# A change to a kernel

A Trainium2 kernel in Tile. Each change is traced through the code before it is run; then its result is given, and at the end why.

## The inputs

From the reference program:

~~~python
D_MODEL = 1024
BATCH = 1
SEQ = 1024
DEPTH = 1
ATT_GROUPS = ((128, 1), (512, 4), (2048, 16))
ATT_HEADS_PER_GROUP = 8
ATT_HEAD_DIM = 64
N_ATT_HEADS = len(ATT_GROUPS) * ATT_HEADS_PER_GROUP
ATT_QKV = N_ATT_HEADS * ATT_HEAD_DIM
ATT_WIDTH = ATT_HEADS_PER_GROUP * ATT_HEAD_DIM
ALIBI_MAX_EXP = 8.0
NEG_INF = -1e30
HGRN_EXPAND = 128
HGRN_HEADS = D_MODEL // HGRN_EXPAND
HGRN_KEY = HGRN_EXPAND
HGRN_VAL = D_MODEL // HGRN_HEADS
HGRN_FDIM = HGRN_HEADS * HGRN_KEY
HGRN_WIDTH = HGRN_HEADS * HGRN_VAL
HGRN_CHUNK = 64
D_FF = ((8 * D_MODEL + 3 * 256 - 1) // (3 * 256)) * 256
DEEPNORM_ALPHA = (2.0 * DEPTH) ** 0.25
DEEPNORM_BETA = (8.0 * DEPTH) ** -0.25
LN_EPS = 1e-5
RMS_EPS = 1e-6
IN_SPLITS = (ATT_QKV, ATT_QKV, ATT_QKV,
             HGRN_FDIM, HGRN_FDIM, HGRN_FDIM,
             HGRN_WIDTH, HGRN_WIDTH,
             D_MODEL, D_MODEL)
IN_COL_SCALE = (1.0, 1.0, DEEPNORM_BETA, 1.0, 1.0, 1.0, DEEPNORM_BETA, 1.0, 1.0, 1.0)
def setup_inputs(seed: int = 0) -> dict:
    key = jax.random.key(seed)
    ks = jax.random.split(key, 20)
    f32 = jnp.float32
    def nrm(k, shape, scale):
        return jax.random.normal(k, shape, f32) * scale
    x = nrm(ks[0], (BATCH, SEQ, D_MODEL), 1.0)
    ln_in_g = 1.0 + nrm(ks[1], (D_MODEL,), 0.02)
    ln_in_b = nrm(ks[2], (D_MODEL,), 0.02)
    piece_keys = jax.random.split(ks[3], len(IN_SPLITS))
    w_in = jnp.concatenate(
        [nrm(pk, (DEPTH, D_MODEL, c), (D_MODEL ** -0.5) * sc)
         for pk, c, sc in zip(piece_keys, IN_SPLITS, IN_COL_SCALE)], axis=-1)
    hgrn_lb = nrm(ks[4], (2, DEPTH + 1, HGRN_FDIM), 0.1)
    hgrn_norm_g = 1.0 + nrm(ks[5], (DEPTH, HGRN_VAL), 0.02)
    w_att_up = nrm(ks[6], (DEPTH, ATT_WIDTH, D_MODEL), ATT_WIDTH ** -0.5)
    w_hgrn_up = nrm(ks[7], (DEPTH, HGRN_WIDTH, D_MODEL), HGRN_WIDTH ** -0.5)
    w_o = nrm(ks[8], (DEPTH, D_MODEL, D_MODEL), (D_MODEL ** -0.5) * DEEPNORM_BETA)
    ln1_g = 1.0 + nrm(ks[9], (DEPTH, D_MODEL), 0.02)
    ln1_b = nrm(ks[10], (DEPTH, D_MODEL), 0.02)
    w_ffn_in = nrm(ks[11], (DEPTH, D_MODEL, 2 * D_FF), (D_MODEL ** -0.5) * DEEPNORM_BETA)
    w_ffn_out = nrm(ks[12], (DEPTH, D_FF, D_MODEL), (D_FF ** -0.5) * DEEPNORM_BETA)
    ln2_g = 1.0 + nrm(ks[13], (DEPTH, D_MODEL), 0.02)
    ln2_b = nrm(ks[14], (DEPTH, D_MODEL), 0.02)
    return {"x": x, "ln_in_g": ln_in_g, "ln_in_b": ln_in_b, "w_in": w_in,
            "hgrn_lb": hgrn_lb, "hgrn_norm_g": hgrn_norm_g,
            "w_att_up": w_att_up, "w_hgrn_up": w_hgrn_up, "w_o": w_o,
            "ln1_g": ln1_g, "ln1_b": ln1_b, "w_ffn_in": w_ffn_in, "w_ffn_out": w_ffn_out,
            "ln2_g": ln2_g, "ln2_b": ln2_b}
def setup_inputs(seed=0):
    import zlib
    import numpy as np
    out = dict(_drawn_inputs(seed))
    spreads = {}
    factors = {'hgrn_lb': 8.0,
     'hgrn_norm_g': 23.431,
     'ln1_g': 7.75,
     'ln1_b': 7.914,
     'ln2_g': 20.715,
     'ln2_b': 21.707,
     'w_att_up': 4.952}
    for name, (base, spread) in spreads.items():
        noise = np.random.default_rng([zlib.crc32(name.encode()), seed]).standard_normal(out[name].shape)
        drawn = base * np.exp(spread * noise) if base else spread * noise
        out[name] = __import__('jax').numpy.asarray(drawn.astype(out[name].dtype))
    for name, factor in factors.items():
        out[name] = (out[name] * factor).astype(out[name].dtype)
    return out
~~~

## The kernel

This version passes the check below. Parts that the changes do not touch are left out, as marked.

~~~python
import math
from contextlib import ExitStack, contextmanager
import numpy as np
import concourse.bass as bass
import concourse.tile as tile
from concourse import mybir
from concourse._compat import with_exitstack
F32 = mybir.dt.float32
F32R = mybir.dt.float32r
I32 = mybir.dt.int32
AF = mybir.ActivationFunctionType
OP = mybir.AluOpType
# ... lines 13 to 15 left out
D = 1024
T = 1024
KT = D // 128
HALF = 512
# ... lines 20 to 22 left out
NJ = NF // 2
FS = [j + NJ * z for j in range(NJ) for z in range(2)]
# ... lines 25 to 34 left out
def make_tables():
# ... lines 36 to 38 left out
    for tau in range(4):
# ... lines 40 to 42 left out
        parts.append(t)
# ... lines 44 to 48 left out
    parts.append(m.reshape(128, 64))
    c = np.arange(256)
    rel = 64 + p[:, None] - c[None]
    parts.append(np.where(np.abs(rel) <= 64, -np.abs(rel), NEG).astype(np.float32))
    c = np.arange(192)
    for h in range(2):
        s = 128 * h + 4 * u + i
        rel = s[:, None] - (c[None] + 64 * h)
        parts.append(np.where(np.abs(rel) <= 64, -4 * np.abs(rel), NEG).astype(np.float32))
    c = np.arange(128)
    for h in range(2):
        e, il = i // 2, i % 2
        rel = 32 * h + u[:, None] - (c % 64)[None]
        same = il[:, None] == (c // 64)[None]
        parts.append(np.where(same, -16 * np.abs(rel), NEG).astype(np.float32))
    half = p // 64
    parts.append(((p[:, None] <= p[None]) | (half[:, None] > half[None])).astype(np.float32))
    parts.append(((p % 64)[:, None] >= np.arange(64)[None]).astype(np.float32))
    return np.ascontiguousarray(np.concatenate(parts, axis=1), dtype=np.float32)
# ... lines 68 to 73 stand in the diff
                 w_o, ln1_g, ln1_b, w_ffn_in, w_ffn_out, ln2_g, ln2_b, tabs, out, dbg=None):
        self.tc, self.nc, self.ctx = tc, tc.nc, ctx
        self.x = x[0]
        self.ln = {"in": (ln_in_g, ln_in_b), "1": (ln1_g[0], ln1_b[0]), "2": (ln2_g[0], ln2_b[0])}
        self.w_in, self.lbw, self.ng = w_in[0], hgrn_lb, hgrn_norm_g[0]
        self.wa, self.wr, self.wo = w_att_up[0], w_hgrn_up[0], w_o[0]
        self.wfi, self.wfo, self.tabs, self.out = w_ffn_in[0], w_ffn_out[0], tabs, out[0]
        self.dbg = dbg or {}
        nc = self.nc
        self.npj = 0
        self.psum = ctx.enter_context(tc.tile_pool(name="psum", bufs=1, space=PSUM))
        self.cst = ctx.enter_context(tc.tile_pool(name="cst", bufs=1))
        self.tiny = ctx.enter_context(tc.tile_pool(name="tiny", bufs=1))
        self.pad(self.cst, CST_PAD)
        self.wpool = self.pool("wp", "right")
        self.wp = self.wpool.__enter__()
        dram = ctx.enter_context(tc.tile_pool(name="dram", bufs=1, space=DRAM))
        def scratch(name, n):
            if name in self.dbg:
                return [self.dbg[name][i] for i in range(n)]
            return [dram.tile([128, 1024], F32, name=f"{name}{i}") for i in range(n)]
        self.att_d = scratch("att", 4)
        self.rec_d = scratch("rec", 8)
        self.tg_d = scratch("tg", 16)
        self.ah_d = scratch("ah", 8)
        self.n1_d = scratch("n1", 8)
        self.ahs_d = scratch("ahs", 8)
        self.hg_d = [{n: dram.tile([128, T], F32, name=f"hg{h}{n}") for n in ("t0", "t1", "q", "v", "g")}
                     for h in range(8)]
        self.at_d = [{(k, g): dram.tile([128, T], F32, name=f"at{j}{k}{g}") for k in "qkv" for g in range(3)}
                     for j in range(4)]
        self.td = [dram.tile([128, 4, HALF], F32, name=f"td{i}") for i in range(3)]
        self.gd = {n: [[dram.tile([128, HALF], F32, name=f"g{n}{z}{j}") for z in zs] for j in range(NJ)]
                   for n, zs in (("a11", "f"), ("a12", "f"), ("s2", "f"), ("s1", "hl"), ("s3", "hl"), ("s4", "hl"))}
        self.gd["a22"] = [dram.tile([128, NJ, HALF], F32, name=f"ga22{z}") for z in "hl"]
        self.consts()
# ... lines 110 to 112 left out
    def ps_pj(self, i=None):
        if i is None:
            self.npj += 1
            i = self.npj
        return self.psum.tile([128, HALF], F32, tag=f"pj{i % 4}", name="pj", bufs=1)
    def ps_sd(self):
        return self.psum.tile([128, HALF], F32, tag="sd", name="sd", bufs=4)
    def consts(self):
# ... lines 121 to 123 left out
        def rest():
            nc.scalar.dma_start(tb[:, 128:192], self.tabs[:, 640:704])
            nc.scalar.dma_start(tb[:, 192:384], self.tabs[:, 1600:TABW])
        self.rest = rest
# ... lines 128 to 139 left out
    def columns(self, pool):
# ... lines 141 to 143 left out
        for name, src, n in (("gin", self.ln["in"][0], 8), ("bin", self.ln["in"][1], 8), ("g1", self.ln["1"][0], 8),
                             ("b1", self.ln["1"][1], 8), ("lb", self.lbw, 32), ("ng", self.ng, 1)):
            nc.scalar.dma_start(rows[r:r + n, :], bass.AP(tensor=src.tensor, offset=src.offset, ap=[[128, n], [1, 128]]))
            at[name] = r
            r += n
        ps = self.ps_sd()
# ... lines 150 to 153 left out
        self.col = {n: a[:, at[n]:at[n] + 8] for n in ("gin", "bin", "g1", "b1")}
        self.lbraw, self.ngraw = b[:, 0:32], b[:, 32:33]
    def vec_bcast(self, pool, src, name):
        t = pool.tile([128, D], F32, name=name)
        self.nc.scalar.dma_start(t, bass.AP(tensor=src.tensor, offset=src.offset, ap=[[0, 128], [1, D]]))
# ... lines 159 to 169 left out
    def split(self, hi, lo, src, eng_hi="act", eng_lo="pool"):
        nc = self.nc
        if eng_hi == "act":
            nc.scalar.copy(hi, src)
        else:
            nc.vector.tensor_copy(hi, src)
        e = nc.gpsimd if eng_lo == "pool" else nc.vector
        e.tensor_sub(lo, src, hi.bitcast(F32))
    def granules(self, pool=None, bufs=4):
        p = pool or self.wp
        return [p.tile([128, 4, 128], F32R, name=n, tag=n, bufs=bufs) for n in ("w_hi", "w_lo")]
    def weights(self, w, r0, nk, c0, pool=None, bufs=2):
# ... lines 182 to 185 left out
        for k0 in range(0, nk, 4):
            hi, lo = self.granules(pool)
            self.split(hi, lo, raw[:, k0:k0 + 4, :])
            out += [(hi[:, k, :], lo[:, k, :]) for k in range(4)]
        return out
    def mm3(self, ps, whi, wlo, xhi, xlo, first, last, **kw):
        nc = self.nc
        nc.tensor.matmul(ps, whi, xhi, start=first, stop=False, **kw)
        nc.tensor.matmul(ps, whi, xlo, start=False, stop=False, **kw)
        nc.tensor.matmul(ps, wlo, xhi, start=False, stop=last, **kw)
    def project(self, w, nk, c0, xhi, xlo, evac):
        self.project_many([(w, nk, c0, evac, self.weights(w, 0, nk, c0))], xhi, xlo)
    def project_many(self, jobs, xhi, xlo):
        for h in range(2):
            s = slice(HALF * h, HALF * (h + 1))
            for _, nk, _, evac, ws in jobs:
                ps = self.ps_pj()
                for k, (hi, lo) in enumerate(ws):
                    self.mm3(ps, hi, lo, xhi[:, k, s], xlo[:, k, s], k == 0, k == nk - 1)
                with self.tc.high_priority(offset=self.evac_ahead):
                    evac(h, ps)
# ... lines 207 to 210 left out
    def transposed(self, pool, n, q, g, b, v=None, bufs=2, on_act=(1, 3, 6)):
        nc = self.nc
        ps = self.ps_sd()
# ... lines 214 to 226 left out
    def phase0(self, pool):
        nc, kept, rest = self.nc, [], []
        def hold(n):
            t = pool.tile([128, D], F32, name=n, tag="xt", bufs=7)
            return t, [t[:, HALF * i:HALF * (i + 1)].rearrange("p (k c) -> p k c", k=4) for i in range(2)]
        xs = []
        def load():
            tt = len(xs)
            if tt < 8:
                xs.append(hold("xt"))
                for h in range(2 if tt == 0 else 1):
                    s = slice(HALF * h, HALF * (h + 1)) if tt == 0 else slice(0, D)
                    nc.sync.dma_start(xs[tt][0][:, s], self.x[128 * tt:128 * (tt + 1), s])
        for tt in range(8):
            for _ in range(4 if tt == 0 else 1):
# ... lines 242 to 246 left out
            if tt == 1:
                self.rest()
# ... lines 249 to 252 left out
            def put(name, v, c=c):
                hi, lo = self.xb[name]
                self.split(hi[:, :, c], lo[:, :, c], v, eng_lo="dve")
            if tt < 4:
                v = [self.half3("v11"), self.half3("v21") if tt == 0 else
                     pool.tile([128, 4, 128], F32, name=f"v21{tt}")]
                kept.append(v)
# ... lines 260 to 307 left out
    def plain(self, dst, g=0, kind="v"):
        nc = self.nc
        def evac(l, ps, add):
            t = self.evh()
            o, s = self.order_dst(t, g, kind), self.order_src(ps, g, kind)
            if add is None:
                nc.scalar.copy(o, s)
            else:
                nc.vector.tensor_tensor(o, self.order_src(add, g, kind), s, OP.add)
            nc.sync.dma_start(dst[:, HALF * l:HALF * (l + 1)], t)
        return evac
    def tanhs(self, dst):
        nc = self.nc
        def evac(l, ps, add):
            t = self.evh()
            if add is not None:
                nc.vector.tensor_add(t, add, ps)
            nc.scalar.activation(t, ps if add is None else t, AF.Tanh, scale=0.5)
            nc.sync.dma_start(dst[:, HALF * l:HALF * (l + 1)], t)
        return evac
    def silu2(self, dst):
        nc = self.nc
        def evac(l, ps, add):
            t, x = self.evh(), ps
            if add is not None:
                x = add
                nc.vector.tensor_add(x, add, ps)
            nc.scalar.activation(t, x, AF.Tanh, scale=0.5)
            nc.vector.scalar_tensor_tensor(t, t, 1.0, x, op0=OP.add, op1=OP.mult)
            nc.sync.dma_start(dst[:, HALF * l:HALF * (l + 1)], t)
# ... lines 338 to 357 left out
    def block(self, n, g, name):
# ... lines 359 to 362 left out
    def stream(self, tiles):
# ... lines 364 to 366 left out
        after = {6: "a11", 7: "a21", 3: "a12", 4: "a22"}
        A = [{b: self.block(0, g, b) for b in ("a11", "a12", "a21", "a22")} for g in range(2)]
# ... lines 369 to 372 left out
        def sums(i):
# ... lines 374 to 377 left out
            with early(n):
                if p == 6:
                    a["s1"] = self.blk.tile([128, 4, 128], F32, name="ws1", tag=f"s1{g}", bufs=1)
                    nc.vector.tensor_add(a["s1"], a["a21"], a["a22"])
                    nc.gpsimd.tensor_sub(a["a21"], a["a11"], a["a21"])
                    nc.vector.tensor_sub(a["a11"], a["s1"], a["a11"])
                    a["s3"], a["s2"] = a["a21"], a["a11"]
                elif p == 3:
                    nc.vector.tensor_sub(a["a12"], a["a12"], a["s2"])
                    a["s4"] = a["a12"]
        def prep(i):
            if i >= len(seq):
                return
            n, g, p = seq[i]
            with early(n):
                ready[i] = self.granules()
                self.split(*ready[i], A[g][self.PRODUCTS[p][0]])
            if p in after and 4 * n + 4 < len(tiles):
                A[g][after[p]] = self.block(n + 1, g, after[p])
        def bank(n, g, b):
            return self.ps_pj(2 * g + (n + b) % 2)
        def keep(ps, tag):
            t = self.ws.tile([128, HALF], F32, name="wkeep", tag=tag, bufs=1)
            nc.scalar.copy(t, ps)
            return t
        for i in range(3):
            prep(i)
        for i, (n, g, p) in enumerate(seq):
# ... lines 406 to 417 left out
            hi, lo = ready.pop(i)
            xhi, xlo = self.xb[self.PRODUCTS[p][1]]
            for k in range(4):
                self.mm3(ps, hi[:, k, :], lo[:, k, :], xhi[:, k, :], xlo[:, k, :], p in (1, 2, 5) and k == 0, k == 3,
                         skip_group_check=True)
# ... lines 423 to 485 left out
    FAR = [(s, 128, s, 0) for s in (2, 3, 4, 5, 8)] + [(2, 640, 5, 640), (3, 640, 8, 640), (4, 640, 9, 0)]
# ... lines 487 to 489 left out
    def att_far(self, j, qk):
# ... lines 491 to 503 left out
        def P2(r, hd):
            s1, _, s, o = self.FAR[2 * r + hd]
# ... lines 506 to 539 left out
        for r in range(4):
            for hd in range(2):
                s1, _, s2, _ = self.FAR[2 * r + hd]
# ... lines 543 to 612 left out
        ps = self.ps_sd()
# ... lines 614 to 629 left out
    def att_near(self, j, pre):
# ... lines 631 to 675 left out
        V = self.turned(v.rearrange("p (k d) -> p k d", k=8), lambda kt: v[:, 128 * kt:128 * kt + 128])
# ... lines 677 to 694 left out
        def tile(tt, hd):
            return P[tt // 2][:, hd, tt % 2, :]
# ... lines 697 to 718 left out
        for n, (kt, o, c0, c1, t, p0) in enumerate(todo):
            for hd in range(2):
                first, last = id(o) not in begun, all(id(z[1]) != id(o) for z in todo[n + 1:])
# ... lines 722 to 762 left out
    def hgrn_dir(self, h, d, st):
# ... lines 764 to 767 left out
        A = st["fa"][:, HALF * d:HALF * d + HALF].rearrange("p (c i) -> p c i", i=64)
# ... lines 769 to 812 left out
    def hgrn_states(self, st, d, kT, vT):
        nc, dec = self.nc, st["dec", d]
        S = self.slot(6 + d, "hS", (8, 128))
# ... lines 816 to 836 left out
    def hgrn_scores(self, st, b):
        nc = self.nc
        px = self.ps_sd().rearrange("p (k c) -> p k c", k=4)
        py = self.ps_sd()[:, :256].rearrange("p (k c) -> p k c", k=4)
# ... lines 841 to 854 left out
        nc.scalar.copy(am[N_, :, F_], self.amx[N_, :, F_])
        nc.scalar.copy(am[F_, :, N_], self.amx[F_, :, N_])
        return am
    def hgrn_out(self, st, b, am, vT, S):
        nc = self.nc
        po = self.ps_sd().rearrange("p (k c) -> p k c", k=4)
        for jj in range(4):
            c = 4 * b + jj
            terms = [(am[:, jj, :], vT[:, c, :])]
            if c > 0:
                terms.append((st["qd", 0][:, c, :], S[0][:, c, :]))
            if c < 7:
                terms.append((st["qd", 1][:, c, :], S[1][:, c, :]))
            for n, (l, r) in enumerate(terms):
# ... lines 869 to 877 left out
    def hgrn_side(self, h, st):
# ... lines 879 to 881 left out
        for d in range(2):
            for _ in self.hgrn_dir(h, d, st):
                yield 1
            if d == 0:
                yield 1
        sg = self.fetch(8, "hg", self.hg_d[h]["g"])
        yield 1
        vT = self.turned(v.rearrange("p (k d) -> p k d", k=8), lambda c: v[:, 128 * c:128 * c + 128])
        k0 = self.hgrn_keys(st, 0)
        yield 3
        S = {0: self.hgrn_states(st, 0, k0, vT)}
        k1 = self.hgrn_keys(st, 1)
        yield 3
        S[1] = self.hgrn_states(st, 1, k1, vT)
        yield 3
        am = [self.hgrn_scores(st, b) for b in range(2)]
        yield -2
        on = [self.hgrn_out(st, b, am[b], vT, S) for b in range(2)]
        yield 2
        for b in range(2):
            pt = self.ps_sd()
# ... lines 903 to 909 left out
    def load_split(self, pool, src, hi, lo):
        raw = pool.tile([128, T], F32, name="st_raw", tag="st", bufs=4)
        self.nc.sync.dma_start(raw, src)
        self.split(hi, lo, raw)
    def phase1(self):
        tiles, units = self.tiles()
        blkpool, wspool, xpool = (self.pool(n, "right") for n in ("blk", "ws1", "xT"))
        self.blk, self.ws, xp = (z.__enter__() for z in (blkpool, wspool, xpool))
        self.xb = {n: [xp.tile([128, 4, HALF], F32R, name=f"x{n}{z}") for z in ("hi", "lo")]
# ... lines 919 to 925 left out
        with self.pool("p0") as p0:
            norm = self.phase0(p0)
            for _ in range(4):
                next(norm)
            for _ in range(2):
                next(work)
            for _ in norm:
# ... lines 933 to 936 left out
        for k in work:
            there = k or there
            if now:
                wait -= 1
                if wait <= 0:
                    w = next(now, None)
# ... lines 943 to 946 left out
            if units and there >= units[0][0]:
                n, i, fetch, rest = units[0]
                if free and pre is None:
                    pre = fetch(i)
                if now is None:
                    now, wait, free = rest(i, pre), 1, False
                    pre, units = None, units[1:]
            elif not units and not now:
# ... lines 955 to 962 left out
                elif late % 3 == 2:
                    next(rs, None)
# ... lines 965 to 971 left out
    def wo_chunk(self, hl, c, eng_lo="pool"):
        nc, wp = self.nc, self.wp
        hi, lo = hl
# ... lines 975 to 977 left out
        self.split(hi[:, :, s], lo[:, :, s], raw, eng_lo=eng_lo)
    def phase2(self):
        nc = self.nc
        gc, bc = self.col["g1"], self.col["b1"]
        with ExitStack() as es:
            self.wrpool = self.pool("wr", "right")
            self.wraw = self.wrpool.__enter__()
            self.wspool = self.pool("ws", "right")
            self.ws = self.wspool.__enter__()
# ... lines 987 to 993 left out
            m1 = mp.tile([128, KT, HALF], F32, name="mT1")
            def mrow(k, h):
                return m1[:, k, :] if h else m0[k // 2][:, k % 2, :]
# ... lines 997 to 1001 left out
            for d in range(8):
                t = tgate(d)
                def evac(h, ps, d=d, t=t):
                    s = slice(HALF * h, HALF * (h + 1))
                    nc.vector.scalar_tensor_tensor(mrow(d, h), t[:, s], 1.0, ps, op0=OP.add, op1=OP.mult)
                self.load_split(sp, self.rec_d[d], self.rh[:, d, :], self.rl[:, d, :])
                self.project(self.wa, 4, 128 * d, self.ah, self.al, evac)
            wo = [[mp.tile([128, KT, HALF], F32R, name=f"wo0{n}") for n in ("hi", "lo")]]
            for d in range(8):
                t = tgate(8 + d)
                def evac(h, ps, d=d, t=t):
                    s = slice(HALF * h, HALF * (h + 1))
                    nc.vector.scalar_tensor_tensor(t[:, s], t[:, s], 1.0, ps, op0=OP.add, op1=OP.mult)
                    nc.vector.tensor_add(mrow(d, h), mrow(d, h), t[:, s])
                self.project(self.wr, KT, 128 * d, self.rh, self.rl, evac)
# ... lines 1017 to 1022 left out
            self.xb = {n: [hp.tile([128, 4, HALF], F32R, name=f"x{n}{z}") for z in ("hi", "lo")]
                       for n in ("t1", "b11", "b21", "t2")}
            wop = es.enter_context(self.pool("wop"))
            wo.append([wop.tile([128, KT, HALF], F32R, name=f"wo1{n}") for n in ("hi", "lo")])
            for c in range(4, 8):
                self.wo_chunk(wo[1], c, "dve")
# ... lines 1029 to 1035 stand in the diff
                for k0 in (0, 4):
                    mh, ml = self.granules()
                    tk = slice(128 * (t % 4), 128 * (t % 4) + 128)
                    if t < 4:
                        for k in (0, 2):
                            self.split(mh[:, k:k + 2, :], ml[:, k:k + 2, :], m0[(k0 + k) // 2][:, :, tk],
                                       eng_lo="dve" if t == 0 and k0 else "pool")
                    else:
                        self.split(mh, ml, m1[:, k0:k0 + 4, tk])
                    ms[t] += [(mh[:, k, :], ml[:, k, :]) for k in range(4)]
            def half(t, hh):
                ps, y = self.ps_pj(), Y[t]
                for k, (mh, ml) in enumerate(ms[t]):
                    whi, wlo = (z[:, k, :] for z in wo[hh])
                    self.mm3(ps, mh, ml, whi, wlo, k == 0, k == KT - 1)
# ... lines 1051 to 1055 left out
            def norm(t):
                y, st = Y[t], MV.pop(t)
                mv = self.tiny.tile([128, 4], F32, name="mv1", tag="bnmv", bufs=3)
                nc.vector.bn_aggr(mv[:, 0:2], st)
                nc.vector.tensor_scalar(mv[:, 2:3], mv[:, 1:2], LN_EPS, None, op0=OP.add)
                nc.gpsimd.tensor_tensor(mv[:, 2:3], mv[:, 2:3], self.mhalf[:, 0:1], OP.pow)
                if t == 7:
                    for h in range(2):
                        s = slice(HALF * h, HALF * (h + 1))
# ... lines 1065 to 1074 stand in the diff
                prep(t)
                load(t)
                half(t, 0)
                if t == 0:
                    continue
                if t == 1:
                    half(0, 1)
                    norm(0)
                    turn(0)
                half(t, 1)
                norm(t)
                if t < 6:
                    turn(t)()
                else:
                    prep(7)
                    load(7)
# ... lines 1091 to 1111 stand in the diff
            hi, lo = self.xb[name]
            self.split(hi[:, :, c], lo[:, :, c], v,
                       eng_lo="dve" if last else "pool")
        if t < 4:
            for i, n in enumerate(("b11", "b21")):
                put(n, v(i))
            return lambda: None
        def later(i, name, v):
            nc.sync.dma_start(self.td[i][:, :, c], v)
        def tmp():
            return pool.tile([128, 4, 128], F32, name="tsum", tag="tsum", bufs=3)
        def less(o, a, i, name):
            hi, lo = (z[:, :, c].bitcast(F32) for z in self.xb[name])
            nc.vector.tensor_sub(o, a, hi)
            nc.vector.tensor_sub(o, o, lo)
        t1, t2 = tmp(), tmp()
        b12 = v(0)
# ... lines 1129 to 1137 stand in the diff
            later(0, "b22", b22)
            t4 = tmp()
            hi, lo = (z[:, :, c].bitcast(F32) for z in self.xb["b21"])
# ... lines 1141 to 1218 stand in the diff
            r = self.rawp.tile([128, KT, 128], F32, name="f_raw", tag="fraw", bufs=4)
            self.nc.sync.dma_start(r, self.wfi[:, c:c + 128].rearrange("(k p) c -> p k c", p=128))
            out.append(r)
        return out
    def ffn_in(self):
        nc = self.nc
        with ExitStack() as es:
            hb = es.enter_context(self.pool("h1b"))
            for n in ("b22", "t3", "t4"):
                self.xb[n] = [hb.tile([128, 4, HALF], F32R, name=f"x{n}{z}") for z in ("hi", "lo")]
            self.fp = fp = es.enter_context(self.pool("ffn", "right"))
            C = {}
            def evac_of(f):
                C[f] = c = fp.tile([128, T], F32, name="fc", tag="fc", bufs=4)
                th = fp.tile([128, T], F32, name="fth", tag="fth", bufs=2)
                def evac(i, l, ps, add):
                    s = slice(HALF * l, HALF * (l + 1))
                    if i == 0:
                        nc.vector.tensor_add(c[:, s], add, ps)
                        nc.scalar.activation(th[:, s], c[:, s], AF.Tanh, scale=0.5)
                        nc.vector.scalar_tensor_tensor(th[:, s], th[:, s], 1.0, c[:, s], op0=OP.add, op1=OP.mult)
                        return
                    u = ps
                    if add is not None:
                        u = fp.tile([128, HALF], F32, name="fu", tag="fu", bufs=2)
                        nc.vector.tensor_add(u, add, ps)
                    nc.vector.scalar_tensor_tensor(c[:, s], th[:, s], 0.5, u, op0=OP.mult, op1=OP.mult)
                return evac
# ... lines 1247 to 1250 left out
            def parts(n, j, v):
                z = small("gh", F32R), small("gl", F32R)
                self.split(*z, v, eng_lo="dve")
                for i, t in enumerate(z):
                    nc.sync.dma_start(self.gd[n][i][:, j, :] if n == "a22" else self.gd[n][j][i], t.bitcast(F32))
            def combine(j, second, part=None):
                a11, a21 = (C[j][:, HALF * l:HALF * (l + 1)] for l in range(2))
                if not second:
                    whole("a11", j, a11)
                    s3 = small("s3")
                    nc.gpsimd.tensor_sub(s3, a11, a21)
                    parts("s3", j, s3)
                    return
                a12, a22 = (C[j + NJ][:, HALF * l:HALF * (l + 1)] for l in range(2))
                if part in (None, 0):
                    whole("a12", j, a12)
                    parts("a22", j, a22)
                if part in (None, 1):
                    C["s1"] = s1 = small("s1")
                    nc.vector.tensor_add(s1, a21, a22)
                    parts("s1", j, s1)
                if part in (None, 2):
                    s2, s4 = small("s2"), small("s4")
                    nc.vector.tensor_sub(s2, C["s1"], a11)
                    nc.vector.tensor_sub(s4, a12, s2)
                    whole("s2", j, s2)
                    parts("s4", j, s4)
            def vecs(v):
                t = fp.tile([128, D], F32, name="ab", tag=f"ab{len(ab)}", bufs=1)
                nc.scalar.dma_start(t, bass.AP(tensor=v.tensor, offset=v.offset, ap=[[0, 128], [1, D]]))
                ab.append(t)
            self.first_evac = [evac_of(FS[p]) for p in range(2)]
            def late_block(i):
                rs = []
                for k in range(4):
                    rs.append(small("t_raw", F32 if k % 2 else F32R).bitcast(F32))
# ... lines 1287 to 1315 stand in the diff
                next(held, None)
                combine((p - 1) // 2, (p - 1) % 2)
                next(grp)
                held = grp
                if p == 3:
                    for v in self.ln["1"]:
                        vecs(v)
                if 5 <= p < 21 and p % 2:
                    t = p // 2 - 2
                    n = fp.tile([128, D], F32, name="res", tag="fc", bufs=4)
# ... lines 1326 to 1329 left out
            self.out_begin(held, combine)
        self.rawpool.__exit__(None, None, None)
        self.h1p.__exit__(None, None, None)
    OUT_ORDER = (1, 2, 6, 5, 3, 7)
    OUT_G = {1: "a11", 2: "a12", 6: "s2", 5: "s1", 7: "s3", 3: "s4"}
    OUT_ROWS = {1: (0, 0), 2: (0, 0), 6: (0, 1), 5: (1, 1), 7: (1, 1), 3: (0, 1)}
    @contextmanager
    def in_order(self, free=()):
        traced = self.nc.cur_bb.bb.instructions
        n = len(traced)
        yield
# ... lines 1341 to 1347 left out
            self.lasts[i.engine] = i.name
    def flat(self):
        return [z.rearrange("p k c -> p (k c)") for z in self.granules()]
    def out_block(self, t, n, j):
        k, c = int(n[1]) - 1, int(n[2]) - 1
# ... lines 1353 to 1359 stand in the diff
        p, j = self.OUT_ORDER[s // NJ], s % NJ
        bank = self.X if p in (1, 6, 7) else self.Z
        for t in range(4):
            c = slice(128 * t, 128 * (t + 1))
            self.mm3(bank[t], g[0][:, c], g[1][:, c], *w, p in (1, 2, 5) and j == 0, j == NJ - 1,
                     skip_group_check=True)
    def out_begin(self, held, combine):
# ... lines 1367 to 1369 left out
        self.X = [self.ps_pj(t) for t in range(4)]
        ready = {}
        def prep(s):
            tag = ("ab0", "ab1", "fth", "fth")[s]
            z = fp.tile([128, T], F32R, name="g01", tag=tag, bufs=1 + (s > 1))
            g, w = (z[:, 0:HALF], z[:, HALF:T]), self.flat()
            raw = self.raws.pop((1, s))
            nc.scalar.copy(g[0], raw)
            nc.vector.tensor_sub(g[1], raw, g[0].bitcast(F32))
            self.split(*w, W["b11", s])
            ready[s] = g, w
            self.raws[1, s + 3] = self.out_raw(1, s + 3)
        with self.in_order():
            r = [self.wraw.tile([128, D], F32, name="w_raw", tag="wraw", bufs=2) for _ in range(2)]
            self.raws = {}
            for j in range(4):
                W["b11", j] = self.out_block(r[j // 2][:, HALF * (j % 2):HALF * (j % 2 + 1)], "b11", j)
                if j < 3:
                    self.raws[1, j] = self.out_raw(1, j)
            prep(0)
            next(held, None)
            prep(1)
            self.out_step(0, *ready[0])
            prep(2)
        with self.in_order((mybir.EngineType.SP,)):
            combine(NJ - 1, 1, 0)
        with self.in_order():
            self.out_step(1, *ready[1])
            prep(3)
# ... lines 1399 to 1403 left out
    def ffn_out(self):
        nc = self.nc
        with ExitStack() as es:
            wb = es.enter_context(self.pool("fow"))
            rp = es.enter_context(self.pool("for", "right"))
            W, Y, S, V, G, A, ready = self.W, {}, {}, [], {}, [], {}
            halves = [slice(HALF * h, HALF * (h + 1)) for h in range(2)]
            steps = [(p, j) for p in self.OUT_ORDER for j in range(NJ)]
            def load(n, j):
                W[n, j] = self.out_block(wb.tile([128, HALF], F32, name=f"W{n}", tag=f"{n}{j}", bufs=1), n, j)
            def rows(t):
                Y[t] = rp.tile([128, D], F32, name="y2", tag=f"y2{t}", bufs=1)
                nc.sync.dma_start(Y[t], self.ahs_d[t])
            def vector(i):
                v = self.ln["2"][i]
                V.append(rp.tile([128, D], F32, name=f"gb{i}"))
                nc.sync.dma_start(V[i], bass.AP(tensor=v.tensor, offset=v.offset, ap=[[0, 128], [1, D]]))
            def acts(s):
                if s >= len(steps):
                    return
                p, j = steps[s]
                d = self.gd[self.OUT_G[p]][j]
                if len(d) == 1:
                    if (p, j) not in self.raws:
                        self.raws[p, j] = self.out_raw(p, j)
                    return
                G[s] = z = pair()
                for t, v in zip(z, d):
                    nc.sync.dma_start(t.bitcast(F32), v)
            def pair():
                return [rp.tile([128, HALF], F32R, name=f"g{n}", tag=f"g{n}", bufs=3) for n in ("hi", "lo")]
            def last_acts(t, i):
                if i == 0:
                    A.append([rp.tile([128, NJ, 128], F32R, name=f"a22{z}", tag=f"a22{z}", bufs=2) for z in "hl"])
                nc.sync.dma_start(A[t][i].bitcast(F32), self.gd["a22"][i][:, :, 128 * t:128 * (t + 1)])
            def sums(s):
                if not 0 <= s < len(steps):
                    return
                p, j = steps[s]
# ... lines 1443 to 1445 left out
                elif p == 6:
                    W["t2", j] = t2 = self.ws.tile([128, HALF], F32, name="wt2", tag="wkeep", bufs=4)
# ... lines 1448 to 1455 left out
            def prep(s):
                if s >= len(steps) or s in ready:
                    return
                p, j = steps[s]
                w = self.flat()
                raw = self.raws.pop((p, j), None)
                if raw is not None:
                    g = pair()
                    nc.scalar.copy(g[0], raw)
                    nc.vector.tensor_sub(g[1], raw, g[0].bitcast(F32))
                else:
                    g = G.pop(s)
                self.split(*w, W[RIGHT[p], j])
                ready[s] = g, w
            def add(t, h, ps):
                nc.vector.tensor_add(Y[t][:, halves[h]], Y[t][:, halves[h]], ps)
            def stat(t, h):
                if t not in S:
                    S[t] = rp.tile([128, 2, 6], F32, name="bns", tag=f"bns{t}", bufs=1)
                nc.vector.bn_stats(S[t][:, h, :], Y[t][:, halves[h]])
# ... lines 1476 to 1481 left out
            def store(t, c=slice(0, D)):
                nc.sync.dma_start(self.out[128 * t:128 * (t + 1), c], Y[t][:, c])
            def whole(t):
                y = Y[t]
                self.normalise(rp, y, y, moments(t))
                nc.gpsimd.tensor_mul(y, y, V[0])
# ... lines 1488 to 1498 stand in the diff
                    nc.vector.scalar_tensor_tensor(y[:, s], y[:, s], mv[:, 0:1], g2[:, s], op0=OP.subtract, op1=OP.mult)
                for s in parts:
                    nc.vector.scalar_tensor_tensor(y[:, s], y[:, s], mv[:, 2:3], b2[:, s], op0=OP.mult, op1=OP.add)
                    store(t, s)
            bulk = {}
            def at(step, f, *a):
                bulk.setdefault(step, []).append((f, *a))
# ... lines 1506 to 1518 left out
            X = self.X
            self.Z = Z = [self.ps_sd() for t in range(4)]
            late, todo = {}, []
            def later(j):
                late[j] = [wb.tile([128, HALF], F32R, name=f"t4{z}", tag=f"{n}{j}", bufs=1)
                           for z, n in (("hi", "b11"), ("lo", "b12"))]
                self.split(*late[j], W["b21", j], eng_lo="dve")
            with self.in_order():
                for j in range(4, 8):
                    load("b11", j)
                prep(4)
                acts(7)
                prep(5)
            for s, (p, j) in enumerate(steps):
                if s < 4:
                    continue
                bank = X if p in (1, 6, 7) else Z
                with self.in_order():
                    sums(s + 2)
                    prep(s + 2)
                    for f, *a in bulk.pop(s, []):
# ... lines 1540 to 1542 left out
                    self.out_step(s, *ready.pop(s))
                    for _ in range(2 if p == 7 else 1):
                        if todo and (p != 2 or j >= NJ - 4):
                            f, *a = todo.pop(0)
                            f(*a)
                    acts(s + (4 if steps[min(s + 4, len(steps) - 1)][0] in (1, 2, 6) else 3))
                if j == NJ - 1:
                    i, h = self.OUT_ROWS[p]
                    adds = [(add, 4 * i + t, h, bank[t]) for t in range(4)]
# ... lines 1552 to 1562 left out
            with self.in_order():
# ... lines 1564 to 1567 left out
                for t in range(4, 8):
                    stat(t, 1)
                for t in range(4):
                    for j in range(NJ):
                        self.mm3(X[t], A[t][0][:, j, :], A[t][1][:, j, :], *late[j], False, j == NJ - 1,
                                 skip_group_check=True)
# ... lines 1574 to 1579 stand in the diff
                    if t == 3:
                        finish(6, [slice(0, D)])
                    add(4 + t, 0, X[t])
                    stat(4 + t, 0)
                finish(7, halves)
        for z in (self.wspool, self.wrpool, self.wpool):
# ... lines 1586 to 1598 left out
def kernel(**inputs):
# ... lines 1600 to 1603 left out
    for name in _INS + ["tabs"]:
        a = make_tables() if name == "tabs" else np.ascontiguousarray(inputs[name])
        arrays[f"in_{name}_dram"] = a
        args.append(nc.dram_tensor(f"in_{name}_dram", a.shape, mybir.dt.from_np(a.dtype), kind="ExternalInput").ap())
    args.append(nc.dram_tensor("out_0_dram", (1, T, D), F32, kind="ExternalOutput").ap())
# ... lines 1609 to 1612 left out
~~~

## The check

Each version is built for the chip and then run in the instruction-level simulator with its race detector on. The run must end, and the outputs must be finite and agree with the reference within bounds. A version can fail by a data race, a semaphore race, a deadlock, NaN or inf, wrong values, a read of memory that it has not written, or a refusal by the build. The simulator fills memory that was never written with NaN and refuses most reads of bytes that still belong to an earlier tile. Tile gives a tile its slot at its first write; tiles of one tag take their slots in the order in which the code first writes them, while other ready work may be reordered; a deadlock over slots is found when the kernel is built.

## Change 1, to the kernel above

~~~diff
--- before.py
+++ after.py
@@ -68,6 +68,63 @@
 CST_PAD = 160
 SMT_PAD = 832
 TABW = 128 * 5 + 64 + 256 + 384 + 256 + 192
+class Group:
+    HOW = {"s1": ("a21", "a22", OP.add, "vector"), "s2": ("s1", "a11", OP.subtract, "vector"),
+           "s3": ("a11", "a21", OP.subtract, "gpsimd"), "s4": ("a12", "s2", OP.subtract, "vector")}
+    def __init__(self, block, raws, swap=False):
+        self.o, self.swap, self.evac = block, swap, None
+        self.A = {f"a{i + 1}{j + 1}": r[:, 4 * j:4 * j + 4, :] for i, r in enumerate(raws) for j in range(2)}
+        self.banks, self.made = {}, {}
+    def sum(self, name):
+        A, o = self.A, self.o
+        if name not in A:
+            a, b, op, e = self.HOW[name]
+            if name in ("s1", "s2"):
+                A[name] = o.ws.tile([128, 4, 128], F32, name="wsum", tag="wsum", bufs=4)
+            else:
+                A[name] = A[a]
+            getattr(o.nc, e).tensor_tensor(A[name], A[a], A[b], op)
+        return A[name]
+    def prep(self, *ns):
+        for n in ns:
+            hi, lo = self.made[n] = self.o.granules()
+            self.o.split(hi, lo, self.sum(self.o.PRODUCTS[n][0]))
+    def product(self, n, bank, first):
+        o = self.o
+        if n not in self.made:
+            self.prep(n)
+        hi, lo = self.made.pop(n)
+        xhi, xlo = o.xb[o.PRODUCTS[n][1]]
+        if first:
+            self.banks[bank] = o.ps_pj() if (bank == 2) != self.swap else o.ps_sd()
+        ps = self.banks[bank]
+        for k in range(4):
+            o.mm3(ps, hi[:, k, :], lo[:, k, :], xhi[:, k, :], xlo[:, k, :], first and k == 0, k == 3,
+                  skip_group_check=True)
+        return ps
+    def keep(self, ps):
+        o = self.o
+        with o.tc.high_priority(offset=o.evac_ahead):
+            t = o.ws.tile([128, HALF], F32, name="wkeep", tag="wkeep", bufs=4)
+            o.nc.scalar.copy(t, ps)
+        return t
+    def out(self, i, l, ps, add):
+        with self.o.tc.high_priority(offset=self.o.evac_ahead):
+            self.evac(i, l, ps, add)
+    def first(self):
+        self.m1 = self.keep(self.product(1, 1, True))
+        self.c11 = self.product(2, 3, True)
+    def steps(self, evac):
+        self.evac = evac
+        self.m5 = self.keep(self.product(5, 2, True))
+        yield
+        self.first()
+        self.out(0, 0, self.c11, self.m1)
+        self.u2 = self.keep(self.product(6, 1, False))
+        self.out(0, 1, self.product(3, 2, False), self.u2)
+        self.out(1, 1, self.product(7, 1, False), self.m5)
+        yield
+        self.out(1, 0, self.product(4, 1, False), None)
 class Block:
     evac_ahead = 1000
     def __init__(self, ctx, tc, x, ln_in_g, ln_in_b, w_in, hgrn_lb, hgrn_norm_g, w_att_up, w_hgrn_up,
@@ -1029,7 +1086,7 @@
             yp = es.enter_context(self.pool("yp"))
             raws, ms, Y, MV = [], {}, {}, {}
             def load(t):
-                Y[t] = yp.tile([128, D], F32, name="y1", tag="y1", bufs=3)
+                Y[t] = yp.tile([128, D], F32, name="y1", tag="y1", bufs=2)
                 nc.sync.dma_start(Y[t], self.ahs_d[t])
             def prep(t):
                 ms[t] = []
@@ -1065,10 +1122,10 @@
                         nc.vector.tensor_scalar(y[:, s], y[:, s], mv[:, 0:1], mv[:, 2:3], op0=OP.subtract, op1=OP.mult)
                 else:
                     self.normalise(yp, y, y, mv)
-            def turn(t):
+            def turn(t, parted=False):
                 on = (0, 1, 3, 4, 6, 7) if t in (4, 5) else (1, 3, 4, 6) if t < 6 else (4, 5, 6, 7)
                 todo = self.h1_blocks(yp, t, lambda q: self.transposed(yp, Y[t], q, gc, bc, None, on_act=on),
-                                      last=t >= 3)
+                                      last=t >= 3, parted=parted)
                 nc.scalar.dma_start(self.n1_d[t], Y[t])
                 return todo
             for t in range(7):
@@ -1091,21 +1148,26 @@
                 if t in (4, 5):
                     raws.append(self.ffn_raws(FS[t - 4]))
             self.lasts = {}
+            self.ahead = g0, g1 = [Group(self, raws[f], f == 1) for f in range(2)]
             with self.in_order():
+                g0.sum("s1")
+                g0.sum("s2")
+                g0.prep(1, 2)
                 half(7, 0)
                 rest = turn(6)
-                self.first_groups = [self.wino_ahead(raws[f], lambda *a, f=f: self.first_evac[f](*a), f)
-                                     for f in range(2)]
-                next(self.first_groups[0])
                 half(7, 1)
                 norm(7)
+                g1.prep(1, 2)
                 rest()
-                next(self.first_groups[0])
-                next(self.first_groups[1])
-                turn(7)()
+                g0.first()
+                rest = turn(7, True)
+                g0.prep(5)
+                g1.first()
+                g0.prep(6)
+                rest()
     PRODUCTS = {5: ("s1", "t1"), 1: ("a11", "b11"), 2: ("a12", "b21"), 6: ("s2", "t2"), 3: ("s4", "b22"),
                 7: ("s3", "t3"), 4: ("a22", "t4")}
-    def h1_blocks(self, pool, t, v, last=False):
+    def h1_blocks(self, pool, t, v, last=False, parted=False):
         nc = self.nc
         c = slice(128 * (t % 4), 128 * (t % 4) + 128)
         def put(name, v):
@@ -1129,9 +1191,12 @@
         less(t1, b12, 0, "b11")
         put("t1", t1)
         b22 = v(1)
-        def rest():
+        def second():
             nc.vector.tensor_sub(t2, b22, t1)
             put("t2", t2)
+        def rest():
+            if not parted:
+                second()
             t3 = tmp()
             nc.vector.tensor_sub(t3, b22, b12)
             later(1, "t3", t3)
@@ -1141,78 +1206,9 @@
             nc.vector.tensor_sub(t4, hi, t2)
             nc.vector.tensor_add(t4, t4, lo)
             later(2, "t4", t4)
+        if parted:
+            second()
         return rest
-    def wino_a(self, A, name):
-        nc = self.nc
-        how = {"s1": ("a21", "a22", OP.add, nc.vector), "s2": ("s1", "a11", OP.subtract, nc.vector),
-               "s3": ("a11", "a21", OP.subtract, nc.gpsimd), "s4": ("a12", "s2", OP.subtract, nc.vector)}
-        if name not in A:
-            a, b, op, e = how[name]
-            A[name] = o = A["sum"]()
-            e.tensor_tensor(o, A[a], A[b], op)
-        return A[name]
-    def wino_parts(self, raws, evac, swap):
-        nc = self.nc
-        A = {"sum": lambda: self.ws.tile([128, 4, 128], F32, name="wsum", tag="wsum", bufs=3)}
-        for i, r in enumerate(raws):
-            for j in range(2):
-                A[f"a{i + 1}{j + 1}"] = r[:, 4 * j:4 * j + 4, :]
-        banks, made = {}, {}
-        def prep(n):
-            hi, lo = made[n] = self.granules()
-            self.split(hi, lo, self.wino_a(A, self.PRODUCTS[n][0]))
-        def product(n, bank, first):
-            if n not in made:
-                prep(n)
-            hi, lo = made[n]
-            xhi, xlo = self.xb[self.PRODUCTS[n][1]]
-            if first:
-                banks[bank] = self.ps_pj() if (bank == 2) != swap else self.ps_sd()
-            ps = banks[bank]
-            for k in range(4):
-                self.mm3(ps, hi[:, k, :], lo[:, k, :], xhi[:, k, :], xlo[:, k, :], first and k == 0, k == 3,
-                         skip_group_check=True)
-            return ps
-        def keep(ps):
-            with self.tc.high_priority(offset=self.evac_ahead):
-                t = self.ws.tile([128, HALF], F32, name="wkeep", tag="wkeep", bufs=4)
-                nc.scalar.copy(t, ps)
-            return t
-        def out(i, l, ps, add):
-            with self.tc.high_priority(offset=self.evac_ahead):
-                evac(i, l, ps, add)
-        return prep, product, keep, out
-    def wino_project(self, raws, evac):
-        prep, product, keep, out = self.wino_parts(raws, evac, False)
-        m5 = keep(product(5, 2, True))
-        yield
-        m1 = keep(product(1, 1, True))
-        out(0, 0, product(2, 3, True), m1)
-        u2 = keep(product(6, 1, False))
-        out(0, 1, product(3, 2, False), u2)
-        out(1, 1, product(7, 1, False), m5)
-        yield
-        out(1, 0, product(4, 1, False), None)
-    def wino_ahead(self, raws, evac, f):
-        prep, product, keep, out = self.wino_parts(raws, evac, f == 1)
-        prep(1)
-        prep(2)
-        yield
-        m1 = keep(product(1, 1, True))
-        c11 = product(2, 3, True)
-        prep(5)
-        yield
-        out(0, 0, c11, m1)
-        prep(6)
-        m5 = keep(product(5, 2, True))
-        u2 = keep(product(6, 1, False))
-        prep(3)
-        prep(7)
-        yield
-        out(0, 1, product(3, 2, False), u2)
-        out(1, 1, product(7, 1, False), m5)
-        yield
-        out(1, 0, product(4, 1, False), None)
     def ffn_raws(self, f):
         out = []
         for c in (128 * f, D_FF + 128 * f):
@@ -1287,29 +1283,43 @@
                     nc.sync.dma_start(rs[k], self.td[i][:, k, :])
                 hi, lo = self.xb[("b22", "t3", "t4")[i]]
                 return [lambda k=k: self.split(hi[:, k, :], lo[:, k, :], rs[k], eng_lo="dve") for k in range(4)]
-            g0, g1 = self.first_groups
+            g0, g1 = self.ahead
+            for g, e in zip(self.ahead, self.first_evac):
+                g.evac = e
             with self.in_order():
+                g0.out(0, 0, g0.c11, g0.m1)
+                g0.m5 = g0.keep(g0.product(5, 2, True))
+                g1.prep(5)
+                g0.u2 = g0.keep(g0.product(6, 1, False))
+                g1.out(0, 0, g1.c11, g1.m1)
+                g1.prep(6)
                 splits = late_block(0)
-                next(g1)
+                g1.m5 = g1.keep(g1.product(5, 2, True))
+                g0.prep(3)
                 splits += late_block(1)
-                next(g0)
+                g1.u2 = g1.keep(g1.product(6, 1, False))
                 for f in splits[:4]:
                     f()
-                next(g1)
-                nxt = self.ffn_raws(FS[2])
+                g0.prep(7)
+                g0.out(0, 1, g0.product(3, 2, False), g0.u2)
                 for f in splits[4:]:
                     f()
+                g1.prep(3)
                 splits = late_block(2)
-                next(g0)
+                g0.out(1, 1, g0.product(7, 1, False), g0.m5)
+                g1.prep(7)
+                g1.out(0, 1, g1.product(3, 2, False), g1.u2)
+                g0.prep(4)
                 for f in splits:
                     f()
-                next(g1)
-                next(g0, None)
+                nxt = self.ffn_raws(FS[2])
+                g1.out(1, 1, g1.product(7, 1, False), g1.m5)
+                g0.out(1, 0, g0.product(4, 1, False), None)
             combine(0, 0)
             ab = []
-            held = g1
+            held = (g1.out(1, 0, g1.product(4, 1, False), None) for _ in range(1))
             for p in range(2, NF):
-                grp = self.wino_project(nxt, evac_of(FS[p]))
+                grp = Group(self, nxt).steps(evac_of(FS[p]))
                 next(grp)
                 if p + 1 < NF:
                     nxt = self.ffn_raws(FS[p + 1])
@@ -1353,7 +1363,7 @@
         self.nc.sync.dma_start(t, self.wfo[128 * (j + NJ * k):128 * (j + NJ * k + 1), HALF * c:HALF * (c + 1)])
         return t
     def out_raw(self, p, j):
-        r = self.ws.tile([128, HALF], F32, name="graw", tag="wsum", bufs=3)
+        r = self.ws.tile([128, HALF], F32, name="graw", tag="wsum", bufs=4)
         self.nc.sync.dma_start(r, self.gd[self.OUT_G[p]][j][0])
         return r
     def out_step(self, s, g, w):
@@ -1488,11 +1498,11 @@
                 ends.append(t)
                 if len(ends) > 1:
                     end()
-            ends = []
+            ends, stores = [], []
             def end():
                 t = ends.pop(0)
                 nc.vector.tensor_add(Y[t], Y[t], V[1])
-                store(t)
+                stores.append(t)
             def finish(t, parts):
                 y, (g2, b2), mv = Y[t], V, moments(t)
                 for s in parts:
@@ -1574,6 +1584,8 @@
                     if t < 2:
                         for i in range(2):
                             last_acts(2 + t, i)
+                    while stores:
+                        store(stores.pop(0))
                     if t in (1, 2):
                         whole(3 + t)
                         end()
~~~

### Trace

1. The diff, hunk by hunk.
 - `Group` replaces `wino_a`, `wino_parts`, `wino_project` and `wino_ahead`. It uses tags `wsum` (4), `wkeep` (4) and the granules `w_hi`/`w_lo` (4), and banks `pj*` and `sd`. `s3` and `s4` now overwrite `a11` and `a12`.
 - `y1` goes from 3 slots to 2.
 - `turn` and `h1_blocks` gain `parted`, which moves the `t2` work ahead of `rest`.
 - The tail of phase 2 is reordered, with granules made earlier.
 - `ffn_in` interleaves g0 and g1 explicitly, and `held` becomes a one-item generator.
 - `out_raw` uses `wsum` with 4 slots.
 - `end` queues into `stores`, and the last loop drains that list.

2. In-place sums: can a value be overwritten before its last use? `A[name] = A[a]` puts s3 = a11 - a21 in a11's bytes and s4 = a12 - s2 in a12's.
 - `steps` runs 5 (s1 = a21 + a22), 1 (reads a11), 2 (reads a12), 6 (s2 = s1 - a11), 3 (s4 over a12), 7 (s3 over a11), 4 (a22). The original a11 is needed by products 1 and s2, both before 7. The original a12 is needed by product 2, before 3.
 - g0 does `sum("s1")`, `sum("s2")`, `prep(1, 2)`, then 5, 6, 3, 7, 4. g1 does 1, 2, 5, 6, 3, 7, 4.
 - The splits that read the old bytes are traced before the overwrite, so Tile records the write-after-read. The operands are F32 in SBUF, on VectorE or GpSimd, which is legal. This closes.

3. Accumulation. Bank 1 takes product 1 with start, is kept as m1, then adds 6 (kept as u2), 7 and 4. Bank 3 takes product 2. Bank 2 takes 5 with start (kept as m5), then 3. The results are m2+m1, m5+m3+u2, m1+m6+m7+m5 and m1+m6+m7+m4, the removed sums. The Trainium skill says a starting matmul clears the written bits of its whole bank and quadrants. Each group has its own bank, and only its first k carries `first`, so no group clears another's bits.

4. Granules: does an allocation come before the release it needs? There are four slots per tag, followed in trace order.
 - `prep(7)` takes the two slots of ms[5]. `g0.prep(1, 2)` takes those of ms[6], whose last reader `half(6, 1)` is earlier.
 - `half(7, 0)` and `half(7, 1)` free ms[7]; `g1.prep(1, 2)` follows them.
 - `g0.first()` frees two; `g0.prep(5)` and, later, `g0.prep(6)` take them. `g1.first()` frees two.
 - In `ffn_in`, g0 product 5 frees one and g1.prep(5) takes a slot freed by `g1.first()`. g1.prep(6) takes the other. g1 product 5, then g0.prep(3); g1 product 6, then g0.prep(7); g0 product 3, then g1.prep(3); g0 product 7, then g1.prep(7); g1 product 3, then g0.prep(4).
 - At most four pairs are live, and each reuse follows its last reader in trace order. The per-engine order made by `in_order` therefore has no backward dependence here.

5. `wkeep` and `wsum`.
 - `wkeep` is written as g0.m1, g1.m1, g0.m5, g0.u2, g1.m5, g1.u2. The fifth needs g0.m1, read by `g0.out(0, 0, ...)` before it. The sixth needs g1.m1, read by `g1.out(0, 0, ...)` before it.
 - `wsum` holds g0 s1, g0 s2, g1 s1, g1 s2: exactly four. The group for p = 2 takes g0's s1, already spent. At the end, `out_raw` starts with three tiles while the last held group needs only product 4, which reads a22.

6. PSUM slots. Let the two `pj` banks of `g1.first()` have indices i and i+1. `half(7, 0)` and `half(7, 1)` had i-2 and i-1 and are added into Y[7] before. g0's bank 2 is i+2, the same tag as `half(7, 0)`, evacuated. The p = 2 group's bank 2 is i+3. The p = 3 group returns to i, g1's bank 1, released by `held` during p = 2. In `sd`, g0 keeps two of four slots through `turn(7, True)`, leaving two for transposes. Then `g0.out(0, 0, ...)` frees one before g1 takes its bank 2. The step finds no cycle.

7. Right operands. Could a product read xb before it is written?
 - Products 1 and 2 use b11 and b21, put for t = 0 to 3.
 - Product 5 uses t1, put by the body of turn(4) to turn(7). Product 6 uses t2; for t = 7 `second()` runs before `return rest`, for the others inside `rest()`. Both are first multiplied in `ffn_in`.
 - b22: `splits[:4]` precede g0 product 3. t3: `splits[4:]` precede g0 product 7. t4: the last splits precede g0 product 4. The order of `late_block` calls and their splits is unchanged, so the raw tiles rotate as they did.
 - For t = 7, `tsum` holds t1, t2, t3, and t4 takes t1's slot after `second()` has read t1. No other `tsum` user stands between body and `rest()`.

8. `y1` with two slots. load(2) needs Y[0], whose last readers are in `turn(0)` under t = 1. load(7) comes under t = 6 with Y[6] live and needs Y[5], read last by `turn(5)` and its store to `n1_d`, both earlier. Two are live at most, Y[6] and Y[7].

9. `fraw`. `nxt = self.ffn_raws(FS[2])` needs two of four slots. g0's last raw readers are prep(7) and prep(4), now traced before it. At p = 2 the next `ffn_raws` is traced before `next(held, None)` makes g1.prep(4), which reads g1's a22. That is outside `in_order`; the split needs no later SP transfer, so it can be issued and free the slot. The lambda-free generator evaluates `g1.out(...)` only on `next`, and `combine(0, 1)` follows it.

10. Evacuation functions. `g.evac = e` is set before any `out`; phase 2 calls only `first`, which uses `keep` and product. th is written by the (0, l) calls before the (1, l) calls read it. `combine(0, 0)` follows g0's (1, 0).

11. Output stores: can a row block be lost? Each `whole` leaves at most one entry in `ends`. At t = 1, `whole(4)` and `end()` empty the list; at t = 2, `whole(5)` and `end()` do so again. The drain at t = 2 stores what t = 1 queued, and the drain at t = 3 stores block 5. `finish` stores 6 and 7 itself. Each Y has its own tag, so a delayed store meets no overwrite.

12. Space. `wsum` grows by 2 KiB per partition while `y1` gives back 4 KiB in phase 2. In `ffn_in` only the 2 KiB growth remains; `small` and several pools are in left-out lines, so that total cannot be formed.

13. Forecast. No ordering, slot, bank or value fault was found. The riskiest new access is the in-place s3 over a11; it closes because `prep` for 6 and for 1 is traced before 7. The residue is the unseen space total in `ffn_in`. A pass is the likelier result.

Verdict before the run: it passes the check (chance of passing: 84 in 100).

### Result

The version passed the check.

## Why change 1 passed

A near version was refused by the build:

~~~text
ValueError: Not enough space for pool "yp" with 22 kb per partition, max_allocated=0 in MemoryType.SB. There was 21.5 kb per partition left
  Pool allocated at kernel.py:1086
  line 1622, in kernel: block_kernel(tc, *args)
~~~

From that version to this one:

~~~diff
--- before.py
+++ after.py
@@ -1087,5 +1087,5 @@
             raws, ms, Y, MV = [], {}, {}, {}
             def load(t):
-                Y[t] = yp.tile([128, D], F32, name="y1", tag="y1", bufs=3)
+                Y[t] = yp.tile([128, D], F32, name="y1", tag="y1", bufs=2)
                 nc.sync.dma_start(Y[t], self.ahs_d[t])
             def prep(t):
~~~

The place that the build's message names is the SBUF space of phase 2. The change raises tag `wsum` from 3 to 4 slots in the right-hand `ws` pool, through `name="wsum", tag="wsum", bufs=4` and `out_raw`. A slot is 4 × 128 fp32, 2 KiB per partition. `yp` opens while `ws` is held.

The near version differs only in `tag="y1", bufs=3`. A `y1` tile is 1024 fp32, 4 KiB per partition. The build refused it: `yp` wanted 22 kb and 21.5 kb was left, 0.5 kb short. With two slots `yp` wants 18 kb, which leaves 3.5 kb. In the kernel before the change, three `wsum` slots would have left about 23.5 kb for the same 22 kb (inferred from these sizes); that protected `bufs=3` there.

Two `y1` slots also suffice in trace order. `load(2)` follows `turn(0)`, and `load(7)` follows `turn(5)()`, so only Y[6] and Y[7] are live at the end. The rule, that a pool must fit what is left when it is opened, comes from the message; the liveness comes from the code. Space in `ffn_in` depends on left-out lines, and the pass shows that it sufficed.

On a chip. No chip run of this version is shown, and a pass in the simulator leaves that open.

The trace in hindsight. The forecast was right. Step 8 decided it with step 12: two live `y1` tiles, and 4 KiB given back against 2 KiB of `wsum` growth. The trace never said that without the cut `yp` would not fit; it looked for the space risk only in `ffn_in`.

Step 10 is false in "phase 2 calls only `first`": phase 2 also calls `g0.sum("s1")`, `g0.sum("s2")` and `prep` on both groups. None of these needs `evac`, so its conclusion stands.

Step 12 left the `ffn_in` total open because of left-out lines; the pass settles that it fits. Step 11 relies partly on the left-out scheduling of `whole`.

To carry over. When a change adds slots to a tag in a pool that stays open, add the bytes to every pool opened later beside it, and check that a slot cut made to pay for them still covers the tiles live together in trace order.
